# A change to a kernel

A Trainium2 kernel in Tile. Each change is traced through the code before it is run; then its result is given, and at the end why.

## The inputs

From the reference program:

~~~python
D_MODEL = 1024
BATCH = 1
SEQ = 1024
DEPTH = 1
MEM_LEN = 256
N_MLSTM_HEADS = 4
MLSTM_HEAD_DIM = 128
MLSTM_WIDTH = N_MLSTM_HEADS * MLSTM_HEAD_DIM
CONV_WIDTH = 4
MLSTM_CHUNK = 128
N_DIFF_HEADS = 4
DIFF_QK_DIM = 64
DIFF_V_DIM = 2 * DIFF_QK_DIM
DIFF_WIDTH = N_DIFF_HEADS * DIFF_V_DIM
Q_BLOCK = 128
N_MEM_HEADS = 4
MEM_HEAD_DIM = 128
MEM_WIDTH = N_MEM_HEADS * MEM_HEAD_DIM
MIX_WIDTH = MLSTM_WIDTH + DIFF_WIDTH + MEM_WIDTH
IN_WIDTHS = (MLSTM_WIDTH, MLSTM_WIDTH, MLSTM_WIDTH,
             2 * N_DIFF_HEADS * DIFF_QK_DIM, 2 * N_DIFF_HEADS * DIFF_QK_DIM, DIFF_WIDTH, DIFF_WIDTH,
             MEM_WIDTH, MEM_WIDTH)
IN_WIDTH = 4608
NORM_EPS = 1e-6
kernel_name = 'hybrid_mlstm_diffattn_memxattn'
_first_inputs = setup_inputs
_narrow_inputs = setup_inputs
~~~

The reference program's inputs, by name, type and shape:

~~~text
x: float32 [1, 1024, 1024]
mem: float32 [1, 256, 1024]
norm_g: float32 [1, 1024]
w_in: float32 [1, 1024, 4608]
conv_w: float32 [1, 4, 512]
conv_b: float32 [1, 512]
wq_m: float32 [1, 4, 128, 128]
wk_m: float32 [1, 4, 128, 128]
wv_m: float32 [1, 4, 128, 128]
w_if: float32 [1, 1536, 8]
b_if: float32 [1, 8]
mnorm_g: float32 [1, 512]
skip_m: float32 [1, 512]
lam_q1: float32 [1, 64]
lam_k1: float32 [1, 64]
lam_q2: float32 [1, 64]
lam_k2: float32 [1, 64]
dnorm_g: float32 [1, 512]
mem_norm_g: float32 [1, 1024]
w_mem_kv: float32 [1, 1024, 1024]
w_out: float32 [1, 1536, 1024]
final_g: float32 [1024]
~~~

## The kernel

This version passes the check below.

~~~python
from contextlib import ExitStack
import concourse.bass as bass
import concourse.tile as tile
from concourse import mybir
from concourse.masks import make_identity
from concourse._compat import with_exitstack
F32 = mybir.dt.float32
F32R = mybir.dt.float32r
BF16 = mybir.dt.bfloat16
AF = mybir.ActivationFunctionType
ALU = mybir.AluOpType
AX = mybir.AxisListType
P = 128
S = 1024
D = 1024
NB = 8
H = 4
EPS = 1e-6
NEG = -1.0e30
LAM_INIT = 0.2
CS = float(P) ** -0.5
BUFS = {"h": 16, "w": 8, "g": 4, "qk": 12, "vd": 4, "p": 4, "pT": 2, "od": 2}
WIDE = ("qk", "od")
C_XM, C_OM, C_ZM, C_QD, C_KD, C_VD, C_ZD, C_QC, C_ZC = [512 * i for i in range(9)]
@with_exitstack
def hybrid_layer(ctx: ExitStack, tc: tile.TileContext, x, mem, norm_g, w_in, conv_w, conv_b, wq_m, wk_m,
                 wv_m, w_if, b_if, mnorm_g, skip_m, lam_q1, lam_k1, lam_q2, lam_k2, dnorm_g, mem_norm_g,
                 w_mem_kv, w_out, final_g, out, dbg=None):
    nc = tc.nc
    act, dve, pool, pe = nc.scalar, nc.vector, nc.gpsimd, nc.tensor
    load = nc.sync.dma_start
    store = nc.sync.dma_start
    x, mem, w_in, w_mem_kv, w_out, out = x[0], mem[0], w_in[0], w_mem_kv[0], w_out[0], out[0]
    cst = ctx.enter_context(tc.tile_pool(name="cst", bufs=1))
    sm = ctx.enter_context(tc.tile_pool(name="sm", bufs=3))
    ps = ctx.enter_context(tc.tile_pool(name="ps", bufs=2, space=bass.MemoryType.PSUM))
    dr = ctx.enter_context(tc.tile_pool(name="dr", bufs=1, space=bass.MemoryType.DRAM))
    big = ctx.enter_context(tc.tile_pool(name="big", bufs=1))
    def slot(tag, name, dt=F32, n=1024):
        tile_ = big.tile([P, max(n, 1040) if tag in WIDE else n], dt, tag=tag, bufs=BUFS[tag], name=name)
        return tile_[:, :n] if tag in WIDE else tile_
    def half(name):
        return slot("g", name, n=512)
    def pj(name):
        return ps.tile([P, 512], F32, tag="pj", name=name)
    def po(name):
        return ps.tile([P, 512], F32, tag="o", name=name)
    def pbig(name):
        return ps.tile([P, 1024], F32, tag="s", name=name)
    def dump(name, idx, ap):
        if dbg is not None and name in dbg:
            nc.sync.dma_start(out=idx(dbg[name]), in_=ap)
    act.preload_act_table_set("natural_log_exp_and_others")
    ident = cst.tile([P, P], F32, name="ident")
    make_identity(nc, ident)
    identb = cst.tile([P, P], BF16, name="identb")
    dve.tensor_copy(out=identb, in_=ident)
    maskb = cst.tile([P, P], BF16, name="maskb")
    dve.memset(maskb, 0.0)
    pool.affine_select(out=maskb, in_=maskb, pattern=[[-1, P]], compare_op=ALU.is_ge, fill=NEG, base=0,
                       channel_multiplier=1)
    mhalf = cst.tile([P, 8], F32, name="mhalf")
    dve.memset(mhalf, -0.5)
    def rsqrt_mean(dst, ssq, n, width, tag):
        t = sm.tile([P, 8], F32, tag="rs", name=f"rs_{tag}")
        dve.tensor_scalar(out=t[:, :width], in0=ssq, scalar1=1.0 / n, scalar2=EPS, op0=ALU.mult, op1=ALU.add)
        pool.tensor_tensor(out=dst, in0=t[:, :width], in1=mhalf[:, :width], op=ALU.pow)
    def split(dst_hi, dst_lo, src):
        act.activation(dst_hi, src, AF.Copy)
        dve.tensor_tensor(out=dst_lo, in0=src, in1=dst_hi.bitcast(F32), op=ALU.subtract)
    def split_w(hi, lo, raw, lo_eng=None):
        pool.tensor_scalar(out=hi, in0=raw, scalar1=1.0, scalar2=0.0, op0=ALU.mult, op1=ALU.add)
        (lo_eng or dve).tensor_tensor(out=lo, in0=raw, in1=hi.bitcast(F32), op=ALU.subtract)
    def sigmoid(dst, src, tmp):
        act.activation(tmp, src, AF.Exp, scale=-1.0)
        act.activation(tmp, tmp, AF.Ln, bias=1.0)
        act.activation(dst, tmp, AF.Exp, scale=-1.0)
    def load_w_pieces(src3, kk, tag, wtag, rtag, lo_eng):
        raw = slot(rtag, f"{tag}r")
        load(out=raw.rearrange("p (k c) -> p k c", k=kk), in_=src3)
        hi, lo = [slot(t_, f"{tag}{t_}{i}", F32R) for i, t_ in enumerate(wtag if isinstance(wtag, tuple) else (wtag, wtag))]
        split_w(hi, lo, raw, lo_eng)
        return [v.rearrange("p (k c) -> p k c", k=kk) for v in (hi, lo)]
    def load_w(src, c0, tag, wtag="w", rtag="w", lo_eng=None):
        return load_w_pieces(src.rearrange("(k p) c -> p k c", p=P)[:, :, c0:c0 + P], 8, tag, wtag, rtag, lo_eng)
    def load_w256(src, c0, tag, wtag, lo_eng=None):
        v = src.rearrange("(k p) c -> p k c", p=P)
        return [load_w_pieces(v[:, 4 * g:4 * g + 4, c0:c0 + 256], 4, f"{tag}{g}", wtag, "w", lo_eng)
                for g in range(2)]
    def hT_ap(t, k, part, c0, n):
        return hT[t, k // 2, part][:, k % 2, c0:c0 + n]
    def proj_T(w, t, tag):
        acc = pj(tag)
        n = 0
        for k in range(8):
            for wp, hp in ((0, 0), (0, 1), (1, 0)):
                pe.matmul(acc, lhsT=w[wp][:, k, :], rhs=hT_ap(t, k, hp, 0, 512), start=n == 0, stop=n == 23)
                n += 1
        return acc
    def proj_N(w2, b, tag):
        acc = pj(tag)[:, :256]
        n = 0
        for k in range(8):
            for hp, wp in ((0, 0), (0, 1), (1, 0)):
                pe.matmul(acc, lhsT=hT_ap(b // 4, k, hp, (b % 4) * P, P), rhs=w2[k // 4][wp][:, k % 4, :],
                          start=n == 0, stop=n == 23)
                n += 1
        return acc
    Y = dr.tile([NB, P, 8, P], F32, name="Yd")
    def store_y(kt, t, ap):
        store(out=Y[4 * t:4 * t + 4, :, kt, :].rearrange("b p s -> p b s"),
              in_=ap.rearrange("p (b s) -> p b s", b=4))
    def norm_transpose(src, blocks, g_, tag, sink):
        gbc, gsrc = g_
        for b in blocks:
            xt = slot("p", f"{tag}x{b}")
            load(out=xt, in_=src[b * P:(b + 1) * P, :])
            if b == 0 and gsrc is not None:
                load(out=gbc, in_=gsrc[0].partition_broadcast(P))
            xn = slot("pT", f"{tag}n{b}")
            ssq = sm.tile([P, 1], F32, tag="ssq", name=f"{tag}ssq{b}")
            act.activation(xn, xt, AF.Square, accum_out=ssq)
            rstd = sm.tile([P, 1], F32, tag="rstd", name=f"{tag}rstd{b}")
            rsqrt_mean(rstd, ssq, D, 1, f"{tag}{b}")
            dve.scalar_tensor_tensor(out=xn, in0=xt, scalar=rstd, in1=gbc, op0=ALU.mult, op1=ALU.mult)
            pt = pbig(f"{tag}pt{b}")
            for k in range(8):
                pe.transpose(out=pt[:, k * P:(k + 1) * P], in_=xn[:, k * P:(k + 1) * P], identity=ident)
            for k0, kk, dhi, dlo in sink(b):
                split(dhi, dlo, pt[:, k0 * P:(k0 + kk) * P].rearrange("p (k t) -> p k t", k=kk))
    mT = [[slot("vd", f"mT{g}{part}", F32R).rearrange("p (k m) -> p k m", k=4) for part in range(2)]
          for g in range(2)]
    hT = {}
    for t in range(2):
        for kp in range(4):
            for part in range(2):
                hT[t, kp, part] = slot("h", f"hT{t}{kp}{part}", F32R).rearrange("p (k t) -> p k t", k=2)
    def m_sink(b):
        return [[4 * g, 4] + [mT[g][part][:, :, b * P:(b + 1) * P] for part in range(2)] for g in range(2)]
    def x_sink(b):
        c = slice((b % 4) * P, (b % 4 + 1) * P)
        return [[2 * kp, 2] + [hT[b // 4, kp, part][:, :, c] for part in range(2)] for kp in range(4)]
    mgbc = slot("qk", "mgbc")
    gbc = slot("qk", "gbc")
    norm_transpose(mem, range(2), (mgbc, mem_norm_g), "m", m_sink)
    kmh = slot("qk", "kmh", F32R).rearrange("p (h m) -> p h m", h=H)
    kml = slot("qk", "kml", F32R).rearrange("p (h m) -> p h m", h=H)
    vm = slot("qk", "vm").rearrange("p (b c) -> p b c", b=2)
    def km_head(h):
        w = load_w(w_mem_kv, h * P, f"wkm{h}")
        acc = pj(f"km{h}")[:, :256]
        n = 0
        for k in range(8):
            for wp, mp_ in ((0, 0), (0, 1), (1, 0)):
                pe.matmul(acc, lhsT=w[wp][:, k, :], rhs=mT[k // 4][mp_][:, k % 4, :], start=n == 0, stop=n == 23)
                n += 1
        split(kmh[:, h, :], kml[:, h, :], acc)
    def vm_cols(cg):
        w2 = load_w256(w_mem_kv, 512 + 256 * cg, f"wvm{cg}", "qk")
        for b in range(2):
            acc = pj(f"vm{cg}{b}")[:, :256]
            n = 0
            for k in range(8):
                for mp_, wp in ((0, 0), (0, 1), (1, 0)):
                    pe.matmul(acc, lhsT=mT[k // 4][mp_][:, k % 4, b * P:(b + 1) * P],
                              rhs=w2[k // 4][wp][:, k % 4, :], start=n == 0, stop=n == 23)
                    n += 1
            act.activation(vm[:, b, cg * 256:(cg + 1) * 256], acc, AF.Copy)
    wcomb = cst.tile([P, 64], F32, name="wcomb")
    def gate_weights():
        wif = sm.tile([P, 12, 8], F32, tag="wif", bufs=1, name="wif")
        load(out=wif, in_=w_if[0].rearrange("(g p) c -> p g c", p=P))
        wsrc, wt = slot("p", "wsrc"), slot("pT", "wt")
        pc = po("wcp")
        for g, src in enumerate((wq_m, wk_m, wv_m)):
            half_ = slice((g % 2) * 512, (g % 2) * 512 + 512)
            raw, wT = wsrc[:, half_], wt[:, half_]
            load(out=raw.rearrange("p (h e) -> p h e", h=H), in_=src[0].rearrange("h d e -> d h e"))
            pt = po(f"wtp{g}")
            for h in range(H):
                pe.transpose(out=pt[:, h * P:(h + 1) * P], in_=raw[:, h * P:(h + 1) * P], identity=ident)
            act.activation(wT, pt, AF.Copy)
            if g == 1:
                for h in range(H):
                    for i in range(2):
                        pe.matmul(pc[:, h * 8:h * 8 + 8], lhsT=wt[:, i * 512 + h * P:i * 512 + (h + 1) * P],
                                  rhs=wif[:, 4 * i + h, :], start=i == 0, stop=i == 1)
        for h in range(H):
            pe.matmul(pc[:, 32 + h * 8:40 + h * 8], lhsT=wt[:, h * P:(h + 1) * P], rhs=wif[:, 8 + h, :], start=True,
                      stop=True)
        dve.tensor_copy(out=wcomb, in_=pc[:, :64])
    qc, szc = {}, {}
    wc_ = {}
    def cross_weights(h):
        qc[h] = slot("qk", f"qch{h}", F32R), slot("qk", f"qcl{h}", F32R)
        szc[h] = slot("od", f"szc{h}", n=1040)[:, :1024]
        wc_[h] = load_w(w_in, C_QC + h * P, f"wqc{h}"), load_w(w_in, C_ZC + h * P, f"wzc{h}")
    def cross_proj(h, t):
        (qh, ql), sz = qc[h], szc[h]
        c = slice(t * 512, t * 512 + 512)
        split(qh[:, c], ql[:, c], proj_T(wc_[h][0], t, f"qc{h}{t}"))
        acc = proj_T(wc_[h][1], t, f"zc{h}{t}")
        sigmoid(sz[:, c], acc, sz[:, c])
        dve.tensor_tensor(out=sz[:, c], in0=acc, in1=sz[:, c], op=ALU.mult)
    def cross_core(h, t):
        (qh, ql), sz = qc[h], szc[h]
        sc = pbig(f"sc{h}{t}").rearrange("p (b m) -> p b m", b=4)
        for b in range(4):
            tok = slice((4 * t + b) * P, (4 * t + b + 1) * P)
            for n, (a_, b_) in enumerate(((qh, kmh), (qh, kml), (ql, kmh))):
                pe.matmul(sc[:, b, :], lhsT=a_[:, tok], rhs=b_[:, h, :], start=n == 0, stop=n == 2)
        nb = sm.tile([P, 4], F32, tag="cnb", name=f"cnb{h}{t}")
        dve.tensor_reduce(out=nb, in_=sc, op=ALU.max, axis=AX.X)
        dve.tensor_scalar(out=nb, in0=nb, scalar1=-CS, scalar2=None, op0=ALU.mult)
        pr = slot("p", f"cp{h}{t}").rearrange("p (b m) -> p b m", b=4)
        sums = sm.tile([P, 4], F32, tag="csum", name=f"csum{h}{t}")
        for b in range(4):
            act.activation(pr[:, b, :], sc[:, b, :], AF.Exp, scale=CS, bias=nb[:, b:b + 1],
                           accum_out=sums[:, b:b + 1])
        dve.reciprocal(out=sums, in_=sums)
        for b in range(4):
            pool.tensor_scalar(out=pr[:, b, :], in0=pr[:, b, :], scalar1=sums[:, b:b + 1], scalar2=0.0,
                               op0=ALU.mult, op1=ALU.add)
        pT = [slot(t_, f"cpT{t_}{h}{t}", F32R).rearrange("p (m s) -> p m s", m=2) for t_ in ("p", "pT")]
        for m in range(2):
            pt = po(f"cpt{h}{t}{m}")
            for b in range(4):
                pe.transpose(out=pt[:, b * P:(b + 1) * P], in_=pr[:, b, m * P:(m + 1) * P], identity=ident)
            split(pT[0][:, m, :], pT[1][:, m, :], pt)
        acc = po(f"oc{h}{t}")
        for m in range(2):
            for n, (a_, b_) in enumerate(((vmh, 0), (vml, 0), (vmh, 1))):
                pe.matmul(acc, lhsT=a_[:, m, h * P:(h + 1) * P], rhs=pT[b_][:, m, :], start=m == 0 and n == 0,
                          stop=m == 1 and n == 2)
        c = slice(t * 512, t * 512 + 512)
        dve.tensor_tensor(out=sz[:, c], in0=acc, in1=sz[:, c], op=ALU.mult)
        store_y(4 + h, t, sz[:, c])
    def x_block(b):
        norm_transpose(x, (b,), (gbc, norm_g if b == 0 else None), "x", x_sink)
    km_head(0)
    km_head(1)
    x_block(0)
    km_head(2)
    x_block(1)
    km_head(3)
    x_block(2)
    vm_cols(0)
    x_block(3)
    vm_cols(1)
    cross_weights(0)
    x_block(4)
    cross_proj(0, 0)
    x_block(5)
    cross_weights(1)
    x_block(6)
    cross_proj(1, 0)
    x_block(7)
    vmh = slot("qk", "vmh", F32R).rearrange("p (b c) -> p b c", b=2)
    vml = slot("qk", "vml", F32R).rearrange("p (b c) -> p b c", b=2)
    split_w(vmh, vml, vm, pool)
    mn = cst.tile([P, H], F32, name="mn")
    sk = cst.tile([P, H], F32, name="sk")
    cb = cst.tile([P, H], F32, name="cb")
    cw = cst.tile([P, 4, H], F32, name="cw")
    bif = cst.tile([P, 8], F32, name="bif")
    load(out=mn, in_=mnorm_g[0].rearrange("(h p) -> p h", p=P))
    load(out=sk, in_=skip_m[0].rearrange("(h p) -> p h", p=P))
    load(out=cb, in_=conv_b[0].rearrange("(h p) -> p h", p=P))
    for k in range(4):
        load(out=cw[:, k, :], in_=conv_w[0][k].rearrange("(h p) -> p h", p=P))
    load(out=bif, in_=b_if[0].partition_broadcast(P))
    dnc = cst.tile([P, H], F32, name="dnc")
    load(out=dnc, in_=dnorm_g[0].rearrange("(h p) -> p h", p=P))
    dve.tensor_scalar(out=dnc, in0=dnc, scalar1=1.0 - LAM_INIT, scalar2=None, op0=ALU.mult)
    lamt = slot("p", "lamt")
    lamv = lamt[:, :256].rearrange("p (i e) -> p i e", i=4)
    for i, v in enumerate((lam_q1, lam_k1, lam_q2, lam_k2)):
        load(out=lamv[:, i, :], in_=v[0].partition_broadcast(P))
    nlam = cst.tile([P, 1], F32, name="nlam")
    lt = lamt[:, 256:384].rearrange("p (i e) -> p i e", i=2)
    ls = cst.tile([P, 2], F32, name="ls")
    for i in range(2):
        dve.tensor_tensor(out=lt[:, i, :], in0=lamv[:, 2 * i, :], in1=lamv[:, 2 * i + 1, :], op=ALU.mult)
    dve.tensor_reduce(out=ls, in_=lt, op=ALU.add, axis=AX.X)
    act.activation(ls, ls, AF.Exp)
    dve.tensor_tensor(out=nlam, in0=ls[:, 1:2], in1=ls[:, 0:1], op=ALU.subtract)
    dve.tensor_scalar(out=nlam, in0=nlam, scalar1=LAM_INIT, scalar2=None, op0=ALU.subtract)
    gate_weights()
    cross_proj(0, 1)
    cross_proj(1, 1)
    for h in range(H):
        if h > 1:
            cross_weights(h)
            for t in range(2):
                cross_proj(h, t)
        if h == H - 1:
            wvd0 = load_w256(w_in, C_VD, "wvd0", "w")
        for t in range(2):
            cross_core(h, t)
    lo64, hi64 = slice(0, 64), slice(64, 128)
    QA, KA, KB, od_, ssq_, zg = {}, {}, {}, {}, {}, {}
    def diff_proj(h):
        w = load_w(w_in, C_QD + h * P, f"wqd{h}")
        q = QA[h] = [slot("qk", f"QA{h}{m}", F32R) for m in range(2)]
        for t in range(2):
            c = slice(t * 512, t * 512 + 512)
            acc = proj_T(w, t, f"qd{h}{t}")
            for m, src, oth in ((0, lo64, hi64), (1, hi64, lo64)):
                act.activation(q[m][src, c], acc[src], AF.Copy)
                dve.tensor_tensor(out=q[m][oth, c], in0=acc[src], in1=q[m][src, c].bitcast(F32), op=ALU.subtract)
        w = load_w(w_in, C_KD + h * P, f"wkd{h}")
        ka = KA[h] = [slot("qk", f"KA{h}{m}", F32R) for m in range(2)]
        kb = KB[h] = [slot("qk", f"KB{h}{m}", F32R) for m in range(2)]
        for t in range(2):
            c = slice(t * 512, t * 512 + 512)
            acc = proj_T(w, t, f"kd{h}{t}")
            for m, src, oth in ((0, lo64, hi64), (1, hi64, lo64)):
                for dst in (src, oth):
                    act.activation(ka[m][dst, c], acc[src], AF.Copy)
                for dst in (src, oth):
                    dve.tensor_tensor(out=kb[m][dst, c], in0=acc[src], in1=ka[m][src, c].bitcast(F32),
                                      op=ALU.subtract)
    def diff_block(h, j):
        if h not in od_:
            od_[h] = slot("od", f"od{h}", n=1040)[:, :1024].rearrange("p (b c) -> p b c", b=NB)
            ssq_[h] = sm.tile([P, NB], F32, tag="dssq", name=f"dssq{h}")
        od, ssq = od_[h], ssq_[h]
        n = (j + 1) * P
        nb = sm.tile([P, 2], F32, tag="dnb", name=f"dnb{h}{j}")
        sums = sm.tile([P, 2], F32, tag="dsum", name=f"dsum{h}{j}")
        pp = []
        for m in range(2):
            sc = pbig(f"ds{h}{j}{m}")
            lhs = QA[h][m][:, j * P:(j + 1) * P]
            for c0 in range(0, n, 512):
                w_ = min(512, n - c0)
                last = c0 + w_ == n
                pe.matmul(sc[:, c0:c0 + w_], lhsT=lhs, rhs=KA[h][m][:, c0:c0 + w_], start=True, stop=False)
                pe.matmul(sc[:, c0:c0 + w_], lhsT=lhs, rhs=KB[h][m][:, c0:c0 + w_], start=False, stop=not last)
                if last:
                    pe.matmul(sc[:, n - P:n], lhsT=identb, rhs=maskb, start=False, stop=True)
            dve.tensor_reduce(out=nb[:, m:m + 1], in_=sc[:, :n], op=ALU.max, axis=AX.X)
            dve.tensor_scalar(out=nb[:, m:m + 1], in0=nb[:, m:m + 1], scalar1=-0.125, scalar2=None, op0=ALU.mult)
            p_ = slot("p", f"dp{h}{j}{m}")
            act.activation(p_[:, :n], sc[:, :n], AF.Exp, scale=0.125, bias=nb[:, m:m + 1], accum_out=sums[:, m:m + 1])
            pp.append(p_)
        dve.reciprocal(out=sums, in_=sums)
        dve.tensor_tensor(out=sums[:, 1:2], in0=sums[:, 1:2], in1=nlam, op=ALU.mult)
        pool.tensor_scalar(out=pp[1][:, :n], in0=pp[1][:, :n], scalar1=sums[:, 1:2], scalar2=0.0, op0=ALU.mult,
                           op1=ALU.add)
        dve.scalar_tensor_tensor(out=pp[0][:, :n], in0=pp[0][:, :n], scalar=sums[:, 0:1], in1=pp[1][:, :n],
                                 op0=ALU.mult, op1=ALU.add)
        pT = slot("pT", f"dpT{h}{j}")
        for g in range(0, j + 1, 4):
            cnt = min(4, j + 1 - g)
            pt = po(f"dpt{h}{j}{g}")
            for i in range(cnt):
                pe.transpose(out=pt[:, i * P:(i + 1) * P], in_=pp[0][:, (g + i) * P:(g + i + 1) * P], identity=ident)
            if g:
                dve.tensor_copy(out=pT[:, g * P:(g + cnt) * P], in_=pt[:, :cnt * P])
            else:
                act.activation(pT[:, g * P:(g + cnt) * P], pt[:, :cnt * P], AF.Copy)
        acc = po(f"dov{h}{j}")[:, :P]
        for i in range(j + 1):
            pe.matmul(acc, lhsT=pT[:, i * P:(i + 1) * P], rhs=vd[h][:, i, :], start=i == 0, stop=i == j)
        dve.tensor_copy(out=od[:, j, :], in_=acc)
        sq = sm.tile([P, P], F32, tag="dsq", name=f"dsq{h}{j}", bufs=2)
        act.activation(sq, acc, AF.Square, accum_out=ssq[:, j:j + 1])
    def diff_z(h):
        w = load_w(w_in, C_ZD + h * P, f"wzd{h}")
        for t in range(2):
            acc = proj_T(w, t, f"zd{h}{t}")
            sg = zg[h, t] = half(f"szd{h}{t}")
            sigmoid(sg, acc, sg)
            dve.scalar_tensor_tensor(out=sg, in0=acc, scalar=dnc[:, h:h + 1], in1=sg, op0=ALU.mult, op1=ALU.mult)
    def diff_finish(h):
        od = od_[h]
        rstd = sm.tile([P, NB], F32, tag="drstd", name=f"drstd{h}")
        rsqrt_mean(rstd, ssq_[h], P, NB, f"d{h}")
        for j in range(NB):
            pool.tensor_scalar(out=od[:, j, :], in0=od[:, j, :], scalar1=rstd[:, j:j + 1], scalar2=0.0,
                               op0=ALU.mult, op1=ALU.add)
        for t in range(2):
            sg = zg[h, t]
            pt = po(f"dot{h}{t}")
            for i in range(4):
                pe.transpose(out=pt[:, i * P:(i + 1) * P], in_=od[:, 4 * t + i, :], identity=ident)
            dve.tensor_tensor(out=sg, in0=pt, in1=sg, op=ALU.mult)
            store_y(h, t, sg)
            dump("yd", lambda a: a[h][:, t * 512:t * 512 + 512], sg)
    vd = [slot("vd", f"vd{h}").rearrange("p (b c) -> p b c", b=NB) for h in range(H)]
    def vd_cols(cg, w2=None):
        w2 = w2 or load_w256(w_in, C_VD + 256 * cg, f"wvd{cg}", "w")
        for b in range(NB):
            acc = proj_N(w2, b, f"vd{cg}{b}")
            act.activation(vd[2 * cg][:, b, :], acc[:, :P], AF.Copy)
            dve.tensor_copy(out=vd[2 * cg + 1][:, b, :], in_=acc[:, P:])
    vd_cols(0, wvd0)
    vd_cols(1)
    diff_proj(0)
    for h in range(H):
        for i, j in enumerate((3, 4, 2, 5, 1, 6, 0, 7)):
            diff_block(h, j)
            if h and i == 2:
                diff_finish(h - 1)
        if h + 1 < H:
            diff_proj(h + 1)
        diff_z(h)
    xm, xcv = [], []
    for h in range(H):
        xm.append(slot("qk" if h < 3 else "vd", f"xm{h}"))
        xcv.append(slot("qk" if h < 3 else "vd", f"xcv{h}"))
    wkm, wvm, wqs = slot("qk", "wkm"), slot("qk", "wvm"), slot("qk", "wqs")
    wkc = wkm[:, :544].rearrange("p (h e) -> p h e", h=H)
    wvc = wvm[:, :544].rearrange("p (h e) -> p h e", h=H)
    wq = wqs[:, :512].rearrange("p (h e) -> p h e", h=H)
    SG = wqs[:, 512:].rearrange("p (b k c) -> p b k c", b=NB, k=8)
    def mlstm_weights():
        load(out=wq, in_=wq_m[0].rearrange("h d e -> d h e"))
        load(out=wkc[:, :, :P], in_=wk_m[0].rearrange("h d e -> d h e"))
        load(out=wvc[:, :, :P], in_=wv_m[0].rearrange("h d e -> d h e"))
        for i, dst in enumerate((wkc, wvc)):
            pool.tensor_scalar(out=dst[:, :, P:], in0=wcomb[:, 32 * i:32 * i + 32].rearrange("p (h c) -> p h c", h=H),
                               scalar1=1.0, scalar2=0.0, op0=ALU.mult, op1=ALU.add)
    QKd = dr.tile([NB, P, 2, H, P], F32, name="QKd")
    SKd = dr.tile([NB, P, H, P], F32, name="SKd")
    KVd = dr.tile([NB, P, 1024], F32, name="KVd")
    SOd = [dr.tile([P, 512], F32, name=f"SOd{b}") for b in range(NB)]
    SZd = [dr.tile([4, P, 512], F32, name=f"SZd{t}") for t in range(2)]
    def xm_proj(h):
        w = load_w(w_in, C_XM + h * P, f"wxm{h}")
        for t in range(2):
            act.activation(xm[h][:, t * 512:(t + 1) * 512], proj_T(w, t, f"xm{h}{t}"), AF.Copy)
        xc = xcv[h]
        act.activation(xc, xm[h], AF.Identity, scale=cw[:, 3, h:h + 1], bias=cb[:, h:h + 1])
        for k in range(3):
            d = 3 - k
            dve.scalar_tensor_tensor(out=xc[:, d:], in0=xm[h][:, :S - d], scalar=cw[:, k, h:h + 1], in1=xc[:, d:],
                                     op0=ALU.mult, op1=ALU.add)
        sg = slot("p", f"xsg{h}")
        sigmoid(sg, xc, sg)
        dve.tensor_tensor(out=xc, in0=xc, in1=sg, op=ALU.mult)
        dump("xcv", lambda a: a[h], xc)
    def qk_head(h):
        xh, xl = slot("qk", f"xh{h}", F32R), slot("qk", f"xl{h}", F32R)
        split(xh, xl, xcv[h])
        for t in range(2):
            c = slice(t * 512, t * 512 + 512)
            tmp = slot("qk", f"qkt{h}{t}")
            for i in range(2):
                acc = po(f"qk{h}{t}{i}")
                for n, (a_, b_) in enumerate(((0, xh), (0, xl), (1, xh))):
                    pe.matmul(acc, lhsT=wqk[a_][:, i, h, :], rhs=b_[:, c], start=n == 0, stop=n == 2)
                act.activation(tmp[:, i * 512:(i + 1) * 512], acc, AF.Copy, scale=1.0 if i else CS)
            for i in range(2):
                store(out=QKd[4 * t:4 * t + 4, :, i, h, :].rearrange("b p s -> p b s"),
                      in_=tmp[:, i * 512:(i + 1) * 512].rearrange("p (b s) -> p b s", b=4))
        tmp = slot("od", f"skx{h}", n=1040)[:, :1024]
        pool.tensor_scalar(out=tmp, in0=xcv[h], scalar1=sk[:, h:h + 1], scalar2=0.0, op0=ALU.mult, op1=ALU.add)
        store(out=SKd[:, :, h, :].rearrange("b p s -> p b s"), in_=tmp.rearrange("p (b s) -> p b s", b=NB))
    def kv_block(b):
        tok = slice(b * P, (b + 1) * P)
        kv = slot("od", f"kv{b}", n=1040)[:, :1024]
        v4 = kv[:, 512:].rearrange("p (g h c) -> p g h c", g=2, h=2)
        sgv = SG[:, b].rearrange("p (s g h) c -> p s g h c", s=2, g=2)
        pk = [po(f"ka{b}{g}")[:, :272].rearrange("p (h c) -> p h c", h=2) for g in range(2)]
        pv = pbig(f"vb{b}")
        for h in range(H):
            pe.matmul(pk[h // 2][:, h % 2, :], lhsT=xcv[h][:, tok], rhs=wkc[:, h, :], start=True, stop=True)
        for h in range(H):
            o = (h // 2) * 512 + (h % 2) * 136
            pe.matmul(pv[:, o:o + 136], lhsT=xm[h][:, tok], rhs=wvc[:, h, :], start=True, stop=True)
        vb = pv.rearrange("p (g r) -> p g r", g=2)[:, :, :272].rearrange("p g (h c) -> p g h c", h=2)
        for g in range(2):
            act.activation(kv[:, g * 256:(g + 1) * 256].rearrange("p (h c) -> p h c", h=2), pk[g][:, :, :P], AF.Copy)
            dve.tensor_copy(out=sgv[:, 0, g], in_=pk[g][:, :, P:])
        dve.tensor_copy(out=v4, in_=vb[:, :, :, :P])
        dve.tensor_copy(out=sgv[:, 1], in_=vb[:, :, :, P:])
        store(out=KVd[b], in_=kv)
    def om_cols(cg, w2, blocks):
        for b in blocks:
            acc = proj_N(w2, b, f"om{cg}{b}")
            so = half(f"so{cg}{b}")[:, :256]
            sigmoid(so, acc, so)
            store(out=SOd[b][:, cg * 256:(cg + 1) * 256], in_=so)
    RBd = dr.tile([2, H, S], F32, name="RBd")
    DCd = dr.tile([H, NB], F32, name="DCd")
    dec = cst.tile([P, H, NB], F32, name="dec")
    colA = cst.tile([P, NB, H], F32, name="colA")
    colW = cst.tile([P, NB, H], F32, name="colW")
    colE = cst.tile([P, NB, H], F32, name="colE")
    def gates():
        G = cst.tile([P, NB, 8], F32, name="G")
        dve.tensor_reduce(out=G, in_=SG.rearrange("p b k c -> p b c k"), op=ALU.add, axis=AX.X)
        dve.tensor_tensor(out=G, in0=G, in1=bif.unsqueeze(1).broadcast_to([P, NB, 8]), op=ALU.add)
        dump("G", lambda a: a, G.rearrange("p b c -> p (b c)"))
        LF = cst.tile([P, NB, H], F32, name="LF")
        L2 = cst.tile([P, NB, H], F32, name="L2")
        act.activation(L2, G[:, :, 4:], AF.Abs)
        act.activation(L2, L2, AF.Exp, scale=-1.0)
        act.activation(L2, L2, AF.Ln, bias=1.0)
        dve.tensor_scalar(out=LF, in0=G[:, :, 4:], scalar1=0.0, scalar2=None, op0=ALU.min)
        dve.tensor_tensor(out=LF, in0=LF, in1=L2, op=ALU.subtract)
        pf, pi = pbig("pf"), pbig("pi")
        for b in range(NB):
            pe.transpose(out=pf[0:H, b * P:(b + 1) * P], in_=LF[:, b, :], identity=ident)
        for b in range(NB):
            pe.transpose(out=pi[0:H, b * P:(b + 1) * P], in_=G[:, b, 0:H], identity=ident)
        rb, rA = slot("vd", "rb"), slot("vd", "rA")
        rM, rd = slot("p", "rM"), slot("p", "rd")
        rneg, rint = slot("p", "rneg"), slot("p", "rint")
        cs_ = slot("pT", "cs")
        rows = lambda a: a[0:H]
        chk = lambda a: a[0:H].rearrange("p (b s) -> p b s", b=NB)
        pool.memset(rows(rd), 1.0)
        pool.memset(chk(rd)[:, :, 0:1], 0.0)
        pool.memset(cs_[0:96], 0.0)
        pool.memset(rows(rneg), 0.0)
        dve.tensor_tensor_scan(out=rows(rb), data0=rows(rd), data1=pf[0:H], initial=0.0, op0=ALU.mult, op1=ALU.add)
        dve.tensor_tensor(out=rows(rA), in0=pi[0:H], in1=rows(rb), op=ALU.subtract)
        act.activation(chk(rneg)[:, 1:, 0], chk(rb)[:, :NB - 1, P - 1], AF.Copy)
        dve.tensor_tensor_scan(out=rows(rM), data0=rows(rneg), data1=rows(rA), initial=0.0, op0=ALU.add, op1=ALU.max)
        mp = cst.tile([H, NB], F32, name="mp")
        pool.memset(mp, 0.0)
        dve.tensor_tensor(out=mp[:, 1:], in0=chk(rb)[:, :NB - 1, P - 1], in1=chk(rM)[:, :NB - 1, P - 1], op=ALU.add)
        dve.tensor_tensor(out=chk(rint), in0=mp.unsqueeze(2).broadcast_to([H, NB, P]), in1=chk(rM), op=ALU.subtract)
        act.activation(rows(rint), rows(rint), AF.Exp)
        act.activation(rows(rd), rows(rM), AF.Copy, scale=-1.0)
        store(out=RBd[0], in_=rows(rd))
        store(out=RBd[1], in_=rows(rint))
        decr = cst.tile([H, NB], F32, name="decr")
        dve.tensor_copy(out=decr, in_=chk(rint)[:, :, P - 1])
        store(out=DCd, in_=decr)
        load(out=dec, in_=DCd.partition_broadcast(P))
        act.activation(cs_[0:H], rows(rA), AF.Copy)
        dve.tensor_tensor(out=cs_[32:32 + H].rearrange("p (b s) -> p b s", b=NB), in0=chk(rA),
                          in1=chk(rM)[:, :, P - 1:P].broadcast_to([H, NB, P]), op=ALU.subtract)
        dve.tensor_tensor(out=cs_[64:64 + H], in0=rows(rb), in1=rows(rM), op=ALU.add)
        pcol = pbig("pcol")
        for b in range(NB):
            pe.transpose(out=pcol[:, b * P:b * P + 96], in_=cs_[0:96, b * P:(b + 1) * P], identity=ident[0:96, 0:96])
        pcv = pcol.rearrange("p (b s) -> p b s", b=NB)
        dve.tensor_copy(out=colA, in_=pcv[:, :, 0:H])
        act.activation(colW, pcv[:, :, 32:32 + H], AF.Exp)
        act.activation(colE, pcv[:, :, 64:64 + H], AF.Exp, scale=-1.0)
    mlstm_weights()
    for h in range(H):
        xm_proj(h)
    wom = load_w256(w_in, C_OM, "wom0", "w")
    for b in range(NB):
        kv_block(b)
    diff_finish(H - 1)
    gates()
    wqk = [slot("qk", f"wqk{part}", F32R).rearrange("p (i h e) -> p i h e", i=2, h=H) for part in range(2)]
    for i, src in enumerate((wq, wkc[:, :, :P])):
        split_w(wqk[0][:, i], wqk[1][:, i], src)
    for h in range(H):
        qk_head(h)
    om_cols(0, wom, range(NB))
    om_cols(1, load_w256(w_in, C_OM + 256, "wom1", "w"), range(NB))
    wzm = [load_w(w_in, C_ZM + h * P, f"wzm{h}", "w", "p") for h in range(H)]
    def zm_half(t):
        for h in range(H):
            acc = proj_T(wzm[h], t, f"zm{h}{t}")
            sg = half(f"szm{h}{t}")
            sigmoid(sg, acc, sg)
            dve.tensor_tensor(out=sg, in0=acc, in1=sg, op=ALU.mult)
            store(out=SZd[t][:, :, h * P:(h + 1) * P].rearrange("b p s -> p b s"),
                  in_=sg.rearrange("p (b s) -> p b s", b=4))
    fg = slot("p", "fg")
    load(out=fg, in_=final_g.partition_broadcast(P))
    hs = lambda a, h, o=0, n=P, st=P: a[:, o + h * st:o + h * st + n]
    ymr_ = {}
    ct_ = {-1: None}
    uu, sk_, soz_ = {}, {}, {}
    def chunk(c):
        tok = slice(c * P, (c + 1) * P)
        kv = slot("qk", f"kvc{c}", n=1032)
        v1 = kv[:, 512:].rearrange("p (h s) -> p h s", h=H)
        load(out=kv[:, :512], in_=KVd[c, :, :512])
        load(out=v1[:, :, :P], in_=KVd[c, :, 512:].rearrange("p (h s) -> p h s", h=H))
        pool.memset(v1[:, :, P:], 1.0)
        t1 = slot("qk", f"t1{c}")
        load(out=t1, in_=QKd[c].rearrange("p g h s -> p (g h s)"))
        rbc = slot("qk", f"rbc{c}")
        for g in range(2):
            load(out=rbc[:, g * 512:(g + 1) * 512].rearrange("p (h s) -> p h s", h=H),
                 in_=RBd[g, :, tok].partition_broadcast(P))
        wc_ = slot("od", f"wc{c}", n=1032)
        t2 = t3 = rbc
        pS = po(f"pS{c}")
        for h in range(H):
            pe.matmul(hs(pS, h), lhsT=hs(t1, h, 512), rhs=hs(t1, h), start=True, stop=True)
        for h in range(H):
            dve.tensor_scalar(out=hs(t3, h), in0=hs(rbc, h), scalar1=colA[:, c, h:h + 1], scalar2=None, op0=ALU.add)
        pool.affine_select(out=t3[:, :512].rearrange("p (h s) -> p h s", h=H),
                           in_=t3[:, :512].rearrange("p (h s) -> p h s", h=H), pattern=[[0, H], [1, P]],
                           compare_op=ALU.is_ge, fill=NEG, base=0, channel_multiplier=-1)
        act.activation(t3[:, :512], t3[:, :512], AF.Exp)
        dve.tensor_tensor(out=t2[:, :512], in0=pS, in1=t3[:, :512], op=ALU.mult)
        dve.tensor_tensor(out=t2[:, 512:], in0=t1[:, :512], in1=t2[:, 512:], op=ALU.mult)
        wav = wc_[:, :516].rearrange("p (h s) -> p h s", h=H)
        for h in range(H):
            pool.tensor_scalar(out=wav[:, h, :], in0=hs(kv, h, 512, 129, 130), scalar1=colW[:, c, h:h + 1],
                               scalar2=0.0, op0=ALU.mult, op1=ALU.add)
        ct = ct_[c - 1]
        two = lambda a: [a[:, g * 512:g * 512 + 260].rearrange("p (h s) -> p h s", h=2) for g in range(2)]
        pn = two(pbig(f"pn{c}"))
        for h in range(H):
            o = pn[h // 2][:, h % 2, :129]
            if c:
                pe.matmul(o, lhsT=hs(t2, h, 512), rhs=ct[:, h, :], start=True, stop=False)
            pe.matmul(o, lhsT=hs(t2, h), rhs=hs(kv, h, 512, 129, 130), start=c == 0, stop=True)
        if c < NB - 1:
            pu = two(pbig(f"pu{c}"))
            for h in range(H):
                pe.matmul(pu[h // 2][:, h % 2, :129], lhsT=hs(kv, h), rhs=wav[:, h, :], start=True, stop=True)
            cn = ct_[c] = wc_[:, 516:].rearrange("p (h s) -> p h s", h=H)
            if c == 0:
                for g in range(2):
                    dve.tensor_copy(out=cn[:, 2 * g:2 * g + 2, :], in_=pu[g][:, :, :129])
            else:
                for h in range(H):
                    dve.scalar_tensor_tensor(out=cn[:, h, :], in0=ct[:, h, :], scalar=dec[:, h, c:c + 1],
                                             in1=pu[h // 2][:, h % 2, :129], op0=ALU.mult, op1=ALU.add)
        r = sm.tile([P, 2, 2], F32, tag="mr", name=f"mr{c}")
        for g in range(2):
            act.activation(r[:, g], pn[g][:, :, 128], AF.Abs)
        r4 = r.rearrange("p g h -> p (g h)")
        dve.tensor_tensor(out=r4, in0=r4, in1=colE[:, c, :], op=ALU.max)
        dve.reciprocal(out=r4, in_=r4)
        uu[c] = t1
        u = t1[:, :512]
        for h in range(H):
            act.activation(hs(u, h), pn[h // 2][:, h % 2, :P], AF.Copy, scale=r4[:, h:h + 1])
    def chunk_out(c):
        u, ym = uu[c][:, :512], uu[c][:, 512:]
        soz = slot("qk", f"soz{c}")
        load(out=soz[:, :512], in_=SOd[c])
        load(out=soz[:, 512:], in_=SZd[c // 4][c % 4])
        skx = half(f"skc{c}")
        load(out=skx, in_=SKd[c].rearrange("p h s -> p (h s)"))
        dve.tensor_tensor(out=u, in0=u, in1=soz[:, :512], op=ALU.mult)
        mv = sm.tile([P, H, 2], F32, tag="mv", name=f"mv{c}")
        for h in range(H):
            st = sm.tile([P, 6], F32, tag="bst", name=f"bst{c}{h}")
            dve.bn_stats(out=st, in_=hs(u, h))
            dve.bn_aggr(out=mv[:, h, :], in_=st)
        rst = sm.tile([P, H], F32, tag="mrs", name=f"mrs{c}")
        dve.tensor_scalar(out=rst, in0=mv[:, :, 1], scalar1=EPS, scalar2=None, op0=ALU.add)
        pool.tensor_tensor(out=rst, in0=rst, in1=mhalf[:, :H], op=ALU.pow)
        for h in range(H):
            dve.tensor_scalar(out=hs(u, h), in0=hs(u, h), scalar1=mv[:, h, 0:1], scalar2=rst[:, h:h + 1], op0=ALU.subtract,
                              op1=ALU.mult)
        pt = po(f"mt{c}")
        for h in range(H):
            pe.transpose(out=hs(pt, h), in_=hs(u, h), identity=ident)
        for h in range(H):
            dve.scalar_tensor_tensor(out=hs(ym, h), in0=hs(pt, h), scalar=mn[:, h:h + 1], in1=hs(skx, h),
                                     op0=ALU.mult, op1=ALU.add)
        dve.tensor_tensor(out=ym, in0=ym, in1=soz[:, 512:], op=ALU.mult)
        dump("ym", lambda a: a[c], ym)
        ymr = ymr_[c] = slot("pT", f"ymr{c}", F32R)
        split(ymr[:, :512], ymr[:, 512:], ym)
    wo = {}
    KORD = (2, 3, 4, 5, 0, 1)
    def load_wo(kps):
        wov = w_out.rearrange("(k p) c -> p k c", p=P)
        for kp in kps:
            for nh in range(2):
                raw = slot("p", f"wor{kp}{nh}")
                load(out=raw.rearrange("p (k c) -> p k c", k=2),
                     in_=wov[:, 2 * kp:2 * kp + 2, nh * 512:(nh + 1) * 512])
                for part in range(2):
                    wo[kp, nh, part] = slot("w" if kp > 3 else "h", f"wo{kp}{nh}{part}", F32R)
                hi, lo = wo[kp, nh, 0], wo[kp, nh, 1]
                act.activation(hi, raw, AF.Copy)
                (pool if nh else dve).tensor_tensor(out=lo, in0=raw, in1=hi.bitcast(F32), op=ALU.subtract)
    yp_ = {}
    def out_prefetch(c):
        yr = slot("p", f"yr{c}")
        load(out=yr, in_=Y[c].rearrange("p k s -> p (k s)"))
        yh, yl = yp_[c] = slot("vd", f"yh{c}", F32R), slot("vd", f"yl{c}", F32R)
        split(yh, yl, yr)
    def out_block(c):
        (yh, yl), ymr = yp_[c], ymr_[c]
        xr = slot("qk", f"xr{c}")
        load(out=xr, in_=x[c * P:(c + 1) * P, :])
        fs = sm.tile([P, 2], F32, tag="fssq", name=f"fssq{c}")
        accs = [pj(f"op{c}{nh}") for nh in range(2)]
        for kps, nhs in (((KORD[:4], (0, 1)), (KORD[4:], (0, 1))) if c == 0 else ((KORD, (0,)), (KORD, (1,)))):
            for nh in nhs:
                for kp in kps:
                    for k in (2 * kp, 2 * kp + 1):
                        yp = [hs(ymr, k), hs(ymr, k, 512)] if k < 4 else [hs(yh, k - 4), hs(yl, k - 4)]
                        for n, (a_, b_) in enumerate(((0, 0), (0, 1), (1, 0))):
                            pe.matmul(accs[nh], lhsT=yp[a_], rhs=wo[kp, nh, b_][:, (k % 2) * 512:(k % 2) * 512 + 512],
                                      start=k == 2 * KORD[0] and n == 0, stop=k == 2 * KORD[-1] + 1 and n == 2)
        for nh in range(2):
            acc = accs[nh]
            cs = slice(nh * 512, (nh + 1) * 512)
            dve.tensor_tensor(out=xr[:, cs], in0=acc, in1=xr[:, cs], op=ALU.add)
            act.activation(acc, xr[:, cs], AF.Square, accum_out=fs[:, nh:nh + 1])
        fr = sm.tile([P, 1], F32, tag="rstd", name=f"frstd{c}")
        dve.tensor_tensor(out=fr, in0=fs[:, 0:1], in1=fs[:, 1:2], op=ALU.add)
        rsqrt_mean(fr, fr, D, 1, f"f{c}")
        for nh in range(2):
            cs = slice(nh * 512, (nh + 1) * 512)
            dve.scalar_tensor_tensor(out=xr[:, cs], in0=xr[:, cs], scalar=fr, in1=fg[:, cs], op0=ALU.mult, op1=ALU.mult)
            store(out=out[c * P:(c + 1) * P, cs], in_=xr[:, cs])
    chunk(0)
    chunk(1)
    zm_half(0)
    chunk_out(0)
    load_wo(KORD[:2])
    zm_half(1)
    load_wo(KORD[2:3])
    out_prefetch(0)
    load_wo(KORD[3:4])
    out_prefetch(1)
    load_wo(KORD[4:])
    chunk(2)
    chunk_out(1)
    for c in range(NB):
        if 0 < c and c + 2 < NB:
            chunk(c + 2)
        if 0 < c < NB - 1:
            chunk_out(c + 1)
        if 1 < c + 1 < NB:
            out_prefetch(c + 1)
        out_block(c)
_INS = ['x', 'mem', 'norm_g', 'w_in', 'conv_w', 'conv_b', 'wq_m', 'wk_m', 'wv_m', 'w_if', 'b_if', 'mnorm_g', 'skip_m',
        'lam_q1', 'lam_k1', 'lam_q2', 'lam_k2', 'dnorm_g', 'mem_norm_g', 'w_mem_kv', 'w_out', 'final_g']
_OUTS = [((1, 1024, 1024), 'float32')]
def kernel(**inputs):
    import numpy as _np
    import concourse.bacc as _bacc
    import concourse.tile as _tile
    from concourse import mybir as _mybir
    from concourse.bass_utils import run_bass_kernel_spmd as _run
    nc = _bacc.Bacc("TRN2", target_bir_lowering=False, num_devices=1)
    arrays, args = {}, []
    for name in _INS:
        a = _np.ascontiguousarray(inputs[name])
        arrays[f"in_{name}_dram"] = a
        args.append(nc.dram_tensor(f"in_{name}_dram", a.shape, _mybir.dt.from_np(a.dtype), kind="ExternalInput").ap())
    for i, (shape, dtype) in enumerate(_OUTS):
        dt = _mybir.dt.from_np(_np.dtype(dtype))
        args.append(nc.dram_tensor(f"out_{i}_dram", shape, dt, kind="ExternalOutput").ap())
    with _tile.TileContext(nc, schedule_with_timeline_sim=True) as tc:
        hybrid_layer(tc, *args)
    r = _run(nc, [arrays], core_ids=[0])
    got = tuple(r.results[0][f"out_{i}_dram"] for i in range(len(_OUTS)))
    return got[0]
~~~

## The check

Each version is built for the chip and then run in the instruction-level simulator with its race detector on. The run must end, and the outputs must be finite and agree with the reference within bounds. A version can fail by a data race, a semaphore race, a deadlock, NaN or inf, wrong values, a read of memory that it has not written, or a refusal by the build. The simulator fills memory that was never written with NaN and refuses most reads of bytes that still belong to an earlier tile. Tile gives a tile its slot at its first write; tiles of one tag take their slots in the order in which the code first writes them, while other ready work may be reordered; a deadlock over slots is found when the kernel is built.

## Change 1, to the kernel above

~~~diff
--- before.py
+++ after.py
@@ -75,18 +75,46 @@
         act.activation(tmp, src, AF.Exp, scale=-1.0)
         act.activation(tmp, tmp, AF.Ln, bias=1.0)
         act.activation(dst, tmp, AF.Exp, scale=-1.0)
-    def load_w_pieces(src3, kk, tag, wtag, rtag, lo_eng):
-        raw = slot(rtag, f"{tag}r")
-        load(out=raw.rearrange("p (k c) -> p k c", k=kk), in_=src3)
-        hi, lo = [slot(t_, f"{tag}{t_}{i}", F32R) for i, t_ in enumerate(wtag if isinstance(wtag, tuple) else (wtag, wtag))]
-        split_w(hi, lo, raw, lo_eng)
+    stream, raws = [], {}
+    def plan_w(src, c0, tag, wide=False, wtag="w", rtag="w"):
+        v = src.rearrange("(k p) c -> p k c", p=P)
+        for g in range(2 if wide else 1):
+            ap = v[:, 4 * g:4 * g + 4, c0:c0 + 256] if wide else v[:, :, c0:c0 + P]
+            stream.append((f"{tag}{g}" if wide else tag, ap, 4 if wide else 8, wtag, rtag))
+    for h in range(H):
+        plan_w(w_mem_kv, h * P, f"wkm{h}")
+    for cg in range(2):
+        plan_w(w_mem_kv, 512 + 256 * cg, f"wvm{cg}", True, "qk")
+    for h in range(H):
+        plan_w(w_in, C_QC + h * P, f"wqc{h}")
+        plan_w(w_in, C_ZC + h * P, f"wzc{h}")
+    for cg in range(2):
+        plan_w(w_in, C_VD + 256 * cg, f"wvd{cg}", True)
+    for h in range(H):
+        for c0, n_, hh in ((C_QD, "wqd", h), (C_KD, "wkd", h), (C_ZD, "wzd", h - 1)):
+            if hh >= 0:
+                plan_w(w_in, c0 + hh * P, f"{n_}{hh}")
+    plan_w(w_in, C_ZD + 3 * P, "wzd3")
+    for h in range(H):
+        plan_w(w_in, C_XM + h * P, f"wxm{h}")
+    for cg in range(2):
+        plan_w(w_in, C_OM + 256 * cg, f"wom{cg}", True)
+    for h in range(H):
+        plan_w(w_in, C_ZM + h * P, f"wzm{h}", False, "w", "p")
+    def fetch_w(n):
+        while len(raws) < min(n, len(stream)):
+            tag, ap, kk, _, rtag = stream[len(raws)]
+            raw = raws[tag] = slot(rtag, f"{tag}r")
+            load(out=raw.rearrange("p (k c) -> p k c", k=kk), in_=ap)
+    def load_w(tag):
+        i = [e[0] for e in stream].index(tag)
+        fetch_w(i + 1 + (tag != "wzc1"))
+        kk, wtag = stream[i][2:4]
+        hi, lo = [slot(wtag, f"{tag}{part}", F32R) for part in range(2)]
+        split_w(hi, lo, raws[tag])
         return [v.rearrange("p (k c) -> p k c", k=kk) for v in (hi, lo)]
-    def load_w(src, c0, tag, wtag="w", rtag="w", lo_eng=None):
-        return load_w_pieces(src.rearrange("(k p) c -> p k c", p=P)[:, :, c0:c0 + P], 8, tag, wtag, rtag, lo_eng)
-    def load_w256(src, c0, tag, wtag, lo_eng=None):
-        v = src.rearrange("(k p) c -> p k c", p=P)
-        return [load_w_pieces(v[:, 4 * g:4 * g + 4, c0:c0 + 256], 4, f"{tag}{g}", wtag, "w", lo_eng)
-                for g in range(2)]
+    def load_w256(tag):
+        return [load_w(f"{tag}{g}") for g in range(2)]
     def hT_ap(t, k, part, c0, n):
         return hT[t, k // 2, part][:, k % 2, c0:c0 + n]
     def proj_T(w, t, tag):
@@ -141,13 +169,13 @@
         c = slice((b % 4) * P, (b % 4 + 1) * P)
         return [[2 * kp, 2] + [hT[b // 4, kp, part][:, :, c] for part in range(2)] for kp in range(4)]
     mgbc = slot("qk", "mgbc")
-    gbc = slot("qk", "gbc")
+    gbc = slot("od", "gbc")
     norm_transpose(mem, range(2), (mgbc, mem_norm_g), "m", m_sink)
     kmh = slot("qk", "kmh", F32R).rearrange("p (h m) -> p h m", h=H)
     kml = slot("qk", "kml", F32R).rearrange("p (h m) -> p h m", h=H)
     vm = slot("qk", "vm").rearrange("p (b c) -> p b c", b=2)
     def km_head(h):
-        w = load_w(w_mem_kv, h * P, f"wkm{h}")
+        w = load_w(f"wkm{h}")
         acc = pj(f"km{h}")[:, :256]
         n = 0
         for k in range(8):
@@ -156,7 +184,7 @@
                 n += 1
         split(kmh[:, h, :], kml[:, h, :], acc)
     def vm_cols(cg):
-        w2 = load_w256(w_mem_kv, 512 + 256 * cg, f"wvm{cg}", "qk")
+        w2 = load_w256(f"wvm{cg}")
         for b in range(2):
             acc = pj(f"vm{cg}{b}")[:, :256]
             n = 0
@@ -194,7 +222,7 @@
     def cross_weights(h):
         qc[h] = slot("qk", f"qch{h}", F32R), slot("qk", f"qcl{h}", F32R)
         szc[h] = slot("od", f"szc{h}", n=1040)[:, :1024]
-        wc_[h] = load_w(w_in, C_QC + h * P, f"wqc{h}"), load_w(w_in, C_ZC + h * P, f"wzc{h}")
+        wc_[h] = load_w(f"wqc{h}"), load_w(f"wzc{h}")
     def cross_proj(h, t):
         (qh, ql), sz = qc[h], szc[h]
         c = slice(t * 512, t * 512 + 512)
@@ -294,13 +322,13 @@
             for t in range(2):
                 cross_proj(h, t)
         if h == H - 1:
-            wvd0 = load_w256(w_in, C_VD, "wvd0", "w")
+            wvd0 = load_w256("wvd0")
         for t in range(2):
             cross_core(h, t)
     lo64, hi64 = slice(0, 64), slice(64, 128)
     QA, KA, KB, od_, ssq_, zg = {}, {}, {}, {}, {}, {}
     def diff_proj(h):
-        w = load_w(w_in, C_QD + h * P, f"wqd{h}")
+        w = load_w(f"wqd{h}")
         q = QA[h] = [slot("qk", f"QA{h}{m}", F32R) for m in range(2)]
         for t in range(2):
             c = slice(t * 512, t * 512 + 512)
@@ -308,7 +336,7 @@
             for m, src, oth in ((0, lo64, hi64), (1, hi64, lo64)):
                 act.activation(q[m][src, c], acc[src], AF.Copy)
                 dve.tensor_tensor(out=q[m][oth, c], in0=acc[src], in1=q[m][src, c].bitcast(F32), op=ALU.subtract)
-        w = load_w(w_in, C_KD + h * P, f"wkd{h}")
+        w = load_w(f"wkd{h}")
         ka = KA[h] = [slot("qk", f"KA{h}{m}", F32R) for m in range(2)]
         kb = KB[h] = [slot("qk", f"KB{h}{m}", F32R) for m in range(2)]
         for t in range(2):
@@ -367,7 +395,7 @@
         sq = sm.tile([P, P], F32, tag="dsq", name=f"dsq{h}{j}", bufs=2)
         act.activation(sq, acc, AF.Square, accum_out=ssq[:, j:j + 1])
     def diff_z(h):
-        w = load_w(w_in, C_ZD + h * P, f"wzd{h}")
+        w = load_w(f"wzd{h}")
         for t in range(2):
             acc = proj_T(w, t, f"zd{h}{t}")
             sg = zg[h, t] = half(f"szd{h}{t}")
@@ -390,7 +418,7 @@
             dump("yd", lambda a: a[h][:, t * 512:t * 512 + 512], sg)
     vd = [slot("vd", f"vd{h}").rearrange("p (b c) -> p b c", b=NB) for h in range(H)]
     def vd_cols(cg, w2=None):
-        w2 = w2 or load_w256(w_in, C_VD + 256 * cg, f"wvd{cg}", "w")
+        w2 = w2 or load_w256(f"wvd{cg}")
         for b in range(NB):
             acc = proj_N(w2, b, f"vd{cg}{b}")
             act.activation(vd[2 * cg][:, b, :], acc[:, :P], AF.Copy)
@@ -428,7 +456,7 @@
     SOd = [dr.tile([P, 512], F32, name=f"SOd{b}") for b in range(NB)]
     SZd = [dr.tile([4, P, 512], F32, name=f"SZd{t}") for t in range(2)]
     def xm_proj(h):
-        w = load_w(w_in, C_XM + h * P, f"wxm{h}")
+        w = load_w(f"wxm{h}")
         for t in range(2):
             act.activation(xm[h][:, t * 512:(t + 1) * 512], proj_T(w, t, f"xm{h}{t}"), AF.Copy)
         xc = xcv[h]
@@ -546,7 +574,7 @@
     mlstm_weights()
     for h in range(H):
         xm_proj(h)
-    wom = load_w256(w_in, C_OM, "wom0", "w")
+    wom = load_w256("wom0")
     for b in range(NB):
         kv_block(b)
     diff_finish(H - 1)
@@ -557,8 +585,8 @@
     for h in range(H):
         qk_head(h)
     om_cols(0, wom, range(NB))
-    om_cols(1, load_w256(w_in, C_OM + 256, "wom1", "w"), range(NB))
-    wzm = [load_w(w_in, C_ZM + h * P, f"wzm{h}", "w", "p") for h in range(H)]
+    om_cols(1, load_w256("wom1"), range(NB))
+    wzm = [load_w(f"wzm{h}") for h in range(H)]
     def zm_half(t):
         for h in range(H):
             acc = proj_T(wzm[h], t, f"zm{h}{t}")
~~~

### Trace

1. Hunks, in the diff's order.
- Hunk 1: `load_w_pieces`, `load_w` and `load_w256` are replaced by a planned list `stream`, a dict `raws`, `fetch_w(n)` and `load_w(tag)`. Each call now also loads the next raw tile of the stream, except at `wzc1`. Tags touched: "w" (8 slots), "qk" (12), "p" (4).
- Hunk 2: `gbc` moves from tag "qk" (12 slots) to tag "od" (2 slots).
- The remaining hunks: call sites pass only the tag. No PSUM bank and no shape changes.

2. Does the plan describe the same data? Narrow: `v[:, :, c0:c0 + P]`, kk 8. Wide: `v[:, 4 * g:4 * g + 4, c0:c0 + 256]`, kk 4. Both match the removed code. The offsets `512 + 256 * cg`, `C_QC + h * P`, `C_VD + 256 * cg` and `C_OM + 256 * cg` match the old calls. `wvm` keeps wtag "qk", and `wzm` keeps rtag "p". `lo_eng` was None at every old call, so dropping it changes nothing. Each raw tile is loaded by `fetch_w(i + 1 + ...)` before `split_w(hi, lo, raws[tag])` reads it. The values are unaffected.

3. Does the plan order match the call order? The plan gives wqd0, wkd0, then wqd1, wkd1, wzd0, then wqd2, wkd2, wzd1, then wqd3, wkd3, wzd2, then wzd3. The code calls `diff_proj(0)`, then per h `diff_proj(h + 1)` and `diff_z(h)`, and at h=3 only `diff_z(3)`. That is the same sequence. At the last entry `min(n, len(stream))` caps the fetch.

4. Tag "od" with `gbc`. There are 2 slots. First writes in code order:
- `gbc`, at `load(out=gbc, ...)` in `x_block(0)`.
- `szc0`, at `sigmoid(sz[:, c], ...)` in `cross_proj(0, 0)`.
- `szc1`, in `cross_proj(1, 0)`.

`szc0` lives until `cross_core(0, 1)`, so `szc1` needs the slot of `gbc`. The last reader of `gbc` is `dve.scalar_tensor_tensor(out=xn, ... in1=gbc ...)` in `x_block(7)`. The code writes `cross_proj(1, 0)` before `x_block(7)`. Is there a cycle, that is, does that reader need anything that waits on `szc1`?

5. Tracing what the `x_block(7)` reader needs.
- `xt = slot("p", "xx7")`: earlier "p" tiles are mx0-1 and xx0-6. Each is released after its own normalisation, and none depends on cross work.
- `xn = slot("pT", "xn7")`: it needs xn5 released after its transposes into `pbig`. Tag "s" up to here holds only norm tiles, which are drained by `split` into "h" (16 tiles in 16 slots).
- `ssq`, `rstd` and `rs` in `sm` rotate up to here among the mem and x blocks only.

The blocked work is the ScalarE `Exp` into `szc1`. It holds one `pj` tile (zc10), and `x_block(7)` uses no `pj` tile. No tag orders `szc1` before any tile of `x_block(7)`. Other ready work may be reordered, so the `Square` of block 7 can run ahead on ScalarE. Then `gbc` is released and `szc1` gets its slot. There is no cycle. From `szc2` on, the tag rotates as in the passing code. `slot("od", "gbc")` allocates 1040 columns and returns 1024, the same as under "qk".

6. Tag "qk". One long-lived tile leaves it. No new tile joins, since the `wvm` raws stay in "w". Pressure only falls.

7. Tag "w" in the first phase. First writes: r(km0), r(km1), hi/lo km0, r(km2), hi/lo km1, r(km3). That is 8 tiles. The ninth, hi km2, needs one release. r(km0) is free after its split, and hi/lo km0 are free after `km_head(0)`'s matmuls, which need only `mT`. Live need per step is two raws plus hi and lo, which is 4 tiles. This phase closes.

8. Tag "w" in the cross phase, the tight place. The hi/lo of wqc0 and wzc0 (4 tiles) live until `cross_proj(0, 1)`. Those of wqc1 and wzc1 live until `cross_proj(1, 1)`.
- `load_w("wzc0")` prefetches r(qc1): 4 + 1 live once r(zc0) is split.
- `load_w("wqc1")` fetches r(zc1), then writes hi and lo: 4 + r(qc1) + r(zc1) + 2 = 8. It fits exactly, and r(qc1) is then released, leaving 7.
- `load_w("wzc1")` has `(tag != "wzc1")` False, so there is no prefetch. hi(zc1) makes 8. lo(zc1) needs a ninth slot while r(zc1) is live as its input.

A ninth live tile disagrees with `"w": 8`, so it is resolved against the passing code. There, too, the count is 4 + 2 + raw + hi + lo = 9. The slot comes from the head-0 weights. `cross_proj(0, 1)` needs `hT[1, ...]` from x blocks 4-7, plus `qc[0]` and `szc[0]`, which are already allocated.

9. Does `cross_proj(0, 1)` get its `pj` slot? Tag "pj" order is qc00, zc00, qc10, zc10, qc01, zc01, with 2 slots. zc10's first write is the matmul with `w[0]`, which is hi(zc1), so it can be written. It then stays live waiting for lo(zc1). qc10 finishes and frees the other slot. qc01 takes that slot, runs on wqc0, and releases the wqc0 tiles. lo(zc1) then gets a slot and zc10 finishes. qc01 needs `x_block(7)`, which steps 4-5 showed free to run. The `"wzc1"` exception matters here: r(qc2) is not first-written before hi(zc1), so zc10 can start. The live set equals the passing one. qc10's split needs two "qk" slots, and step 6 made one more available.

10. Cross heads 2 and 3. `load_w("wqc2")` fetches r(qc2) and r(zc2) after heads 0 and 1 finish their projections. Peak per head is 4 + next raw + own raw = 6. At `load_w256("wvd0")`: the head-3 weights can be released, then r(vd00), r(vd01), four hi/lo tiles and the prefetched r(vd10) are written, at most 7. `load_w256("wvd1")` follows `vd_cols(0, wvd0)`, which releases the wvd0 tiles without needing wvd1.

11. Diff and xm phases. Each step holds hi, lo, its own raw and the next raw. The prefetched raw waits across `diff_block` calls, which use no "w" tile. This closes at 4 of 8.

12. The wom phase. The four `wom0` tiles plus r(om10) stay live through `kv_block`, `gates` and `qk_head`, none of which uses "w". `om_cols(0, ...)` then frees wom0 without needing wom1.

13. Tag "p" prefetch. `load_w("wom11")` fetches r(zm0) into "p". The earlier "p" tiles from `gates` (rM, rd, rneg, rint) are released when `gates` ends, and `gates` needs nothing from wzm. r(zm0) is split once "w" frees after `om_cols(0)`. At most two "p" raws are needed at once. The eight wzm hi/lo tiles fill "w" after `om_cols(1)`, whose `pj` and "g" tiles precede `zm_half`. `fg` follows r(zm3) in tag order, as it did before.

14. Races and space. The prefetching DMAs write fresh tiles that are read under the same name, and Tile generates the waits. `BUFS` and the tile widths are unchanged, so space is unchanged.

15. Weighing. No data, shape or race fault was found. The riskiest new access is the first write of `szc1`, which waits for `gbc` to be read in the later-written `x_block(7)`. It closes because the line `dve.scalar_tensor_tensor(out=xn, in0=xt, scalar=rstd, in1=gbc, ...)` depends on no tile behind `szc1`. The eight-slot squeeze on "w" is held by `(tag != "wzc1")`. The remaining risk is a slot deadlock at build time in this region. The forecast is a pass.

Verdict before the run: it passes the check (chance of passing: 66 in 100).

### Result

The version passed the check.

## Why change 1 passed

A near version deadlocked:

~~~text
DeadlockException: Deadlock detected!
Tile wzc10_665 (needed by I-667, InstTensorScalarPtr from kernel.py::73) is waiting for a slot of tag 'w' of pool 'big' (bufs=8); all of that tag's slots are held by wqc00_534, wqc01_535, wqc10_659, wqc11_660, wqc2r_663, wzc00_540, wzc01_541, wzc1r_657.
If the tiles on a line above must be live at the same time, raise bufs= for their tag or give some of them another tag.
  line 779, in kernel: with _tile.TileContext(nc, schedule_with_timeline_sim=True) as tc:
~~~

From that version to this one:

~~~diff
--- before.py
+++ after.py
@@ -20,5 +20,4 @@
 LAM_INIT = 0.2
 CS = float(P) ** -0.5
-AHEAD = 1
 BUFS = {"h": 16, "w": 8, "g": 4, "qk": 12, "vd": 4, "p": 4, "pT": 2, "od": 2}
 WIDE = ("qk", "od")
@@ -110,5 +109,5 @@
     def load_w(tag):
         i = [e[0] for e in stream].index(tag)
-        fetch_w(i + 1 + AHEAD)
+        fetch_w(i + 1 + (tag != "wzc1"))
         kk, wtag = stream[i][2:4]
         hi, lo = [slot(wtag, f"{tag}{part}", F32R) for part in range(2)]
~~~

The tightest place is tag "w" (`"w": 8`) at `cross_weights(1)`. The deciding rule is the check's: tiles of one tag are first written in code order, and the slot is given at the first write.

In the near version, `fetch_w(i + 1 + AHEAD)` loads the wqc2 raw tile before hi(zc1). The message lists eight holders: hi and lo of wqc0, wzc0 and wqc1 (six tiles), `wzc1r_657` and `wqc2r_663`. `wzc10_665` is the ninth, and none of the eight can be released:
- The two raw tiles need their own splits, which need "w" slots.
- wqc1 lives until `cross_proj(1, 1)`.
- wqc0 and wzc0 wait for `cross_proj(0, 1)`. Its "pj" tiles qc01 and zc01 follow zc10 in tag order, and zc10's first matmul reads hi(zc1). The message does not name "pj"; this link comes from the code.

With `fetch_w(i + 1 + (tag != "wzc1"))` there are seven holders, so hi(zc1) takes the eighth slot. zc10 starts, qc01 takes the other "pj" slot and frees wqc0, and lo(zc1) gets a slot. The original kernel held the same seven, because it loaded only the raw tile it was splitting.

`gbc` in "od" holds because its last reader in `x_block(7)` needs nothing behind `szc1`.

On a chip. No chip run of this version is shown, and a pass in the simulator leaves that open.

The trace in hindsight. Steps 8 and 9 decided it. They counted seven holders, placed hi(zc1) in the eighth slot, and traced how qc01 frees wqc0 for lo(zc1). The near run confirms step 9's claim that the `"wzc1"` exception matters: its message shows `wqc2r_663` in the slot that `wzc10_665` needs.

One detail of step 10 is false: r(vd00) is not written at `load_w256("wvd0")` after the head-3 weights are released. `load_w("wzc3")` prefetches it, ahead of hi and lo of wzc3. The bound of 7 still holds. Step 5 leaves out that the two mem blocks' "s" tiles drain into `mT` in tag "vd", not "h"; its conclusion is unaffected.

Step 15 named the first write of `szc1` as the riskiest access, but the near run points to the "w" squeeze, which step 15 listed second. Step 5 rested on the scheduler running block 7's `Square` ahead of the blocked `Exp`. The build settles that, and it also settles the slot deadlock that step 15 left open.

To carry over. When a change prefetches the next tile into a shared tag, count that tag's live tiles at each first write where weights are held across later calls. Then check whether the work that releases a holder sits behind the blocked tile in another tag's write order, such as a two-slot PSUM tag.
